# A change to a kernel

A Trainium2 kernel in Tile. Each change is traced through the code before it is run; then its result is given, and at the end why.

## The inputs

From the reference program:

~~~python
D_MODEL = 1024
BATCH = 1
SEQ = 1024
DEPTH = 1
CHUNK = 64
SUB = 16
N_SUB = CHUNK // SUB
EPS = 1e-6
A_HEADS = 8
A_DK = 128
A_KEY = A_HEADS * A_DK
A_DV = D_MODEL // A_HEADS
B_HEADS = 4
B_KEY = D_MODEL // 2
B_DK = B_KEY // B_HEADS
B_DV = D_MODEL // B_HEADS
B_RANK = 16
B_GATE_NORM = 16.0
C_HEADS = 8
C_DK = 128
C_KEY = C_HEADS * C_DK
C_DV = D_MODEL // C_HEADS
C_CONV = 4
C_QKV = 2 * C_KEY + D_MODEL
D_FF = 4 * D_MODEL
N_BRANCH = 3
SPLITS = (A_KEY, A_KEY, D_MODEL, D_MODEL,
          B_KEY, B_KEY, D_MODEL, B_RANK, D_MODEL,
          C_QKV, C_HEADS, C_HEADS, D_MODEL,
          N_BRANCH * D_MODEL)
N_IN = 2 * A_KEY + 2 * D_MODEL + 2 * B_KEY + 2 * D_MODEL + B_RANK + C_QKV + 2 * C_HEADS + D_MODEL + N_BRANCH * D_MODEL
_first_inputs = first_inputs
_narrow_inputs = first_inputs
D_MIX = D_MODEL
HEAD_DIM = 64
A_WIDTH = 3 * D_MIX // 8
A_HEADS_2 = A_WIDTH // HEAD_DIM
A_BLOCK = 128
B_WIDTH = 3 * D_MIX // 8
B_HEADS_2 = B_WIDTH // HEAD_DIM
def setup_inputs(seed=0):
    out = dict(first_inputs(seed))
    for name, value in second_inputs(seed + 1).items():
        if name != "x":
            out[name + "_2"] = value
    return out
def setup_inputs(seed=0):
    import zlib
    import numpy as np
    out = dict(_drawn_inputs(seed))
    spreads = {}
    factors = {'norm_mix_g_2': 8.0,
     'a_v_norm_g_2': 8.0,
     'a_spatial_w_2': 2.679,
     'a_spatial_b_2': 8.0,
     'b_conv_b_2': 8.0,
     'b_rg_w_2': 8.0,
     'b_rg_b_2': 64.0,
     'b_ig_w_2': 7.202,
     'b_ig_b_2': 64.0,
     'b_lambda_2': 4.785,
     'c_a_re_2': 64.0,
     'c_a_im_2': 39.048,
     'c_log_dt_2': 6.667,
     'c_b_re_2': 58.112,
     'c_b_im_2': 59.992,
     'c_c_re_2': 57.696,
     'c_c_im_2': 60.248,
     'c_glu_w_2': 7.092,
     'c_glu_b_2': 8.0,
     'mix_out_norm_g_2': 8.0,
     'norm_ffn_g_2': 8.0,
     'router_group_w_2': 4.708,
     'router_group_b_2': 8.0,
     'router_expert_w_2': 5.799,
     'router_expert_b_2': 64.0,
     'expert_w_gate_2': 4.708,
     'expert_w_up_2': 4.353,
     'expert_w_down_2': 4.366,
     'final_norm_g_2': 8.364}
    for name, (base, spread) in spreads.items():
        noise = np.random.default_rng([zlib.crc32(name.encode()), seed]).standard_normal(out[name].shape)
        drawn = base * np.exp(spread * noise) if base else spread * noise
        out[name] = jnp.asarray(drawn.astype(out[name].dtype))
    for name, factor in factors.items():
        out[name] = (out[name] * factor).astype(out[name].dtype)
    return out
~~~

## The kernel

This version passes the check below. Parts that the changes do not touch are left out, as marked.

~~~python
import math
from contextlib import ExitStack
import concourse.bass as bass
import concourse.tile as tile
from concourse import mybir
from concourse._compat import with_exitstack
import concourse._compat as _compat
def _quiet(msg, *args, **kwargs):
    pass
_compat.warn_once_per_call_stack = _quiet
_compat.log.warn_once_per_call_stack = _quiet
F32 = mybir.dt.float32
# ... lines 13 to 16 left out
OP = mybir.AluOpType
# ... lines 18 to 24 left out
T = 1024
D = 1024
NT = 8
EPS = 1e-6
PASSES = ((0, 0), (0, 1), (1, 0))
ORDER = [4 * g + j for j in range(4) for g in range(4)]
def bcast_rows(ap, n, parts=128):
    return bass.AP(tensor=ap.tensor, offset=ap.offset, ap=[[0, parts], [1, n]])
class Kern:
    PRI, PRC = 4000, 8000
    AHEAD = 6
    W_Q0, W_LV, W_S, W_FI, W_T, W_H, W_BI = 2.79, 2.35, 1.0, 4.5, 1.69, 1.6, 40.0
    W_FL, W_PC, W_R, W_FB, W_F0, W_D = 13.26, 16.93, 1.0, 21.76, 18.6, 5.0
    B_RAW, B_TE, LATE, B_RW, B_HL, ROUTE, EARLY = 2, 2, 2, 7, 10, 4, 6
    T_B, LEAD = 1, 3
    def __init__(s, ctx, tc, A, out, dbg):
        s.ctx, s.tc, s.nc, s.A, s.out, s.dbg = ctx, tc, tc.nc, A, out, dbg or {}
        s.clk = 0.0
        s.cst = ctx.enter_context(tc.tile_pool(name="cst", bufs=1))
# ... lines 44 to 51 left out
    def pool(s, name, side=None):
        return s.tc.tile_pool(name=name, bufs=1, side=side, reuse_waits="tile")
# ... lines 54 to 60 left out
    def psd(s):
        return s.pp.tile([128, 512], F32, name="pd", tag="pd", bufs=4)
    def psl(s):
        return s.pp.tile([128, 512], F32, name="pl", tag="pl", bufs=2)
    def pss(s):
        return s.pp.tile([128, 512], F32, name="ps", tag="ps", bufs=1)
    def pst(s):
        return s.pp.tile([128, 512], F32, name="pt", tag="pt", bufs=1)
    def consts(s):
        nc, cst = s.nc, s.cst
        with s.pool("cw") as w:
# ... lines 72 to 83 left out
            s.ident = cst.tile([128, 128], F32, name="ident")
# ... lines 85 to 105 left out
    def rsqrt(s, out, in_, scale, eps, n):
        nc = s.nc
        nc.vector.tensor_scalar(out, in_, scale, eps, op0=OP.mult, op1=OP.add)
        nc.gpsimd.tensor_tensor(out, out, s.mhalf[:, :n], op=OP.pow)
# ... lines 110 to 112 left out
    def piece(s, parts, k, at=None):
# ... lines 114 to 188 left out
    def drive(s, blocks, queues):
        cur, state = None, [None] * len(queues)
        while True:
            best, moved = None, False
            for n, q in enumerate(queues):
# ... lines 194 to 197 left out
                st = state[n]
# ... lines 199 to 240 left out
    def phase0(s, hT):
        nc, A = s.nc, s.A
# ... lines 243 to 255 left out
        for t in range(NT):
            nxt = norm(t + 1) if t < NT - 1 else None
# ... lines 258 to 264 left out
        nc, tc, A = s.nc, s.tc, s.A
# ... lines 266 to 285 left out
        free = s.free = dict(ic=4, ia=3, G=2, Gc=1, V=1)
# ... lines 287 to 289 left out
        on = s.on
# ... lines 291 to 379 left out
        nc, A, cst = s.nc, s.A, s.c1
# ... lines 381 to 407 left out
        s.on = {}
# ... lines 409 to 412 left out
    def small1(s, hT, w_in, QB):
        nc, A, cst, wk = s.nc, s.A, s.c1, s.wk
# ... lines 415 to 450 left out
        nc.scalar.activation(u, u, AF.Exp, scale=-1.0)
# ... lines 452 to 481 left out
        rw = s.wc.tile([64, 256], F32, name="rw", tag="oc", bufs=1)
# ... lines 483 to 487 left out
    def decay_b(s):
        nc, A, wk = s.nc, s.A, s.wk
# ... lines 490 to 493 left out
        for h in range(4):
# ... lines 495 to 497 left out
            for th in range(2):
# ... lines 499 to 501 left out
                mn.append(wk.tile([128, 512], F32, name="gmn", tag="tmp2", bufs=2))
# ... lines 503 to 554 left out
    def gla(s, qkf, key, j, vc, dv, gc, osc, first, flush):
        nc, wk, flag, free = s.nc, s.wk, s.flag, s.free
# ... lines 557 to 642 left out
        V = s.V
        S = None
        n = 512 // dv
        last = key == ("B", 3)
# ... lines 647 to 677 left out
        V = wk.tile([128, 8, 256], F32, name="V", tag="V", bufs=1)
# ... lines 679 to 736 left out
        nc.scalar.activation(acc, R, AF.Copy, scale=s.cw[:, 3, ci:ci + 1])
# ... lines 738 to 770 left out
    def prep_c(s, P):
# ... lines 772 to 778 left out
        be = s.wc.tile([128, 8, 128], F32, name="be", tag="be", bufs=1)
# ... lines 780 to 799 left out
        kT = s.wc.tile([128, T], F32, name="kT", tag="wc", bufs=3)
        for g in range(2):
            pt = s.pst()
            for c in range(4):
                s.tr(pt[:, c * 128:(c + 1) * 128], Kt[:, 4 * g + c], s.ident)
# ... lines 805 to 807 left out
        for dst, rhs in ((be, kT), (E, q)):
            for g in range(2):
                ps = s.pst()
                for c in range(4):
                    x = slice((4 * g + c) * 128, (4 * g + c + 1) * 128)
# ... lines 813 to 816 left out
            if dst is be:
                for b in range(4):
                    x = slice(32 * b, 32 * b + 32)
                    nc.scalar.dma_start(s.nb_d.rearrange("(c b) (j i) -> b j c i", b=4, i=32)[b], be[x, :, x])
        nc.vector.tensor_mul(q, q, br.rearrange("p c i -> p (c i)"))
        P.update(Kt=Kt, kT=kT, N=be, Q=E)
    def prep_v(s, P):
# ... lines 824 to 826 left out
        for g in range(2):
            pt = s.pst()
            for c in range(4):
                s.tr(pt[:, c * 128:(c + 1) * 128], v[:, (4 * g + c) * 128:(4 * g + c + 1) * 128], s.ident)
# ... lines 831 to 852 left out
    def inverse(s, P):
        nc, wk = s.nc, s.wk
        Y, N = s.Y, P["N"]
        for b in range(4):
            x = slice(32 * b, 32 * b + 32)
# ... lines 858 to 862 left out
        for g in range(2):
            pt = s.pst()
            for c in range(4):
                s.tr(pt[:, c * 128:(c + 1) * 128], Y[:, 4 * g + c], s.ident)
# ... lines 867 to 869 left out
        for a in (0, 64):
            b = a + 32
            xa, xb = slice(a, a + 32), slice(b, b + 32)
            ps = s.pst()
# ... lines 874 to 879 left out
            ps = s.pst()
# ... lines 881 to 886 left out
            if a == 0:
                ps = s.pst()
# ... lines 889 to 894 left out
        lo, up = slice(0, 64), slice(64, 128)
        ps = s.pst()
# ... lines 897 to 901 left out
        ps = s.pst()
# ... lines 903 to 907 left out
    def chain_c(s, P, flush):
# ... lines 909 to 926 left out
        for c in range(8):
            x = slice(c * 128, (c + 1) * 128)
            if c % 4 == 0:
                oc = s.wc.tile([128, 512], F32, name="oc", tag="oc", bufs=1)
            pb = s.pst()
# ... lines 932 to 948 left out
            mm(po, P["Q"][:, c], vn, stop=S is None)
# ... lines 950 to 971 left out
    def gain(s, pool, name):
        g = pool.tile([128, D], F32, name="gain", tag="gain", bufs=2)
        s.nc.scalar.dma_start(g, bcast_rows(s.A[name], D))
        return g
    def residual(s, pool, row, x_src, x_dst, gpost, gnext, hT, t, hr=2):
        nc = s.nc
        xt = pool.tile([128, D], F32, name="xr", tag="xr", bufs=2)
        nc.sync.dma_start(xt, x_src.rearrange("(t p) d -> t p d", p=128)[t])
        h = pool.tile([128, D], F32, name="hr", tag="hr", bufs=hr)
        st = pool.tile([128, 4], F32, name="st", tag="st", bufs=4)
        nc.scalar.activation(h, row, AF.Square, accum_out=st[:, 0:1])
        nc.vector.tensor_mul(row, row, gpost)
        s.rsqrt(st[:, 1:2], st[:, 0:1], 1.0 / D, EPS, 1)
        nc.vector.scalar_tensor_tensor(xt, row, st[:, 1:2], xt, op0=OP.mult, op1=OP.add)
        nc.sync.dma_start(x_dst.rearrange("(t p) d -> t p d", p=128)[t], xt)
        nc.scalar.activation(h, xt, AF.Square, accum_out=st[:, 2:3])
        s.rsqrt(st[:, 3:4], st[:, 2:3], 1.0 / D, EPS, 1)
        nc.vector.scalar_tensor_tensor(h, xt, st[:, 3:4], gnext, op0=OP.mult, op1=OP.mult)
        s.to_T(h, hT[t // 4], t % 4)
    def phase2(s, yT_d, x1_d):
        nc, tc, A = s.nc, s.tc, s.A
# ... lines 993 to 995 left out
        with s.pool("pw", "right") as pw, s.pool("p2") as pl:
            yT = s.yT
            W = []
            for k in range(8):
                for kw in {0: (0, 1, 2, 3), 4: (4, 5, 6, 7)}.get(k, ()):
                    W.append([s.piece([w[:, kw:kw + 1, nh * 512:(nh + 1) * 512]], 1,
                                      (pw, "wo", 13) if 2 * kw + nh < 13 else None) for nh in range(2)])
# ... lines 1003 to 1009 left out
            for t in range(8):
                o1 = pl.tile([128, D], F32, name="o1", tag="o1", bufs=3)
                ps = [s.psd(), s.psd()]
                for k in range(8):
                    for nh in range(2):
                        for i, (a, b) in enumerate(PASSES):
                            nc.tensor.matmul(ps[nh], yT[t // 4][:, a, k, (t % 4) * 128:(t % 4) * 128 + 128],
                                             W[k][nh][:, b, 0], start=(k == 0 and i == 0),
                                             stop=(k == 7 and i == 2))
                for nh in range(2):
                    nc.scalar.copy(o1[:, nh * 512:(nh + 1) * 512], ps[nh])
# ... lines 1021 to 1024 left out
    def phase3(s, hT, x1_d, x2_d):
        nc, tc, A = s.nc, s.tc, s.A
        up, down = A["w_up"][0], A["w_down"][0]
        dv = down.rearrange("(f p) n -> p f n", p=128)
        hN = [None, None]
        with s.pool("p3", "right") as pl, s.pool("p3a") as pa:
            ups = {}
            def expand(fb, at=(None,) * 4):
                U = ups[fb] = {}
                def ev(n, th, ps):
                    if th == 0:
                        U[n] = pl.tile([128, 2, T], F32R, name="uT", tag="uT", bufs=s.LATE * 2)
                    x = slice(th * 512, (th + 1) * 512)
# ... lines 1038 to 1043 left out
            def contract(fbs, P, t, nh):
                ps = s.psd()
# ... lines 1046 to 1052 left out
                o = acc[:, t, nh * 512:(nh + 1) * 512]
# ... lines 1054 to 1058 left out
            def rows(fb, nh, at=None):
                return [s.piece([dv[:, 2 * fb + k:2 * fb + k + 1, nh * 512:(nh + 1) * 512]], 1, at)
# ... lines 1061 to 1064 left out
            acc = pa.tile([128, 8, D], F32, name="acc")
            for fb in range(16 - s.LATE):
                if fb > 1:
                    s.dense_ch(hT, *expand(fb))
                for nh in range(2):
                    P = rows(fb, nh)
                    for t in range(8):
                        contract([fb], [P], t, nh)
# ... lines 1073 to 1078 left out
            with s.pool("p3b") as pb:
                gp = s.gain(pb, "ln_mlp_post")
                gn = s.gain(pb, "norm_mix_g_2")
                P = [[rows(fb, nh, (pb, "wd", 4 * s.LATE - 2) if nh == 0 or fb < 15 else None)
                      for fb in late] for nh in range(2)]
                for t in range(8):
                    for nh in range(2):
                        contract(late, P[nh], t, nh)
# ... lines 1087 to 1098 left out
    def s5_tables(s, pl):
        nc, A, cst = s.nc, s.A, s.cst
        V = nc.vector
# ... lines 1102 to 1107 left out
        pt = s.pst()
        for i in range(3):
            nc.tensor.transpose(pt[:, i * 8:(i + 1) * 8], src[:, i].rearrange("q g p -> q (g p)"),
                                s.ident[:8, :8])
        k = pl.tile([128, 20, 8], F32, name="s5k")
        V.tensor_copy(k[:, 0:3], pt[:, :24].rearrange("p (a q) -> p a q", a=3))
        are, aim, dt = k[:, 0], k[:, 1], k[:, 2]
# ... lines 1115 to 1118 left out
        V.tensor_scalar(t, th, 0.15915494309189535, None, op0=OP.mult)
        V.tensor_scalar(t, t, 12582912.0, None, op0=OP.add)
        V.tensor_scalar(t, t, 12582912.0, None, op0=OP.subtract)
# ... lines 1122 to 1125 left out
        nc.scalar.activation(sh, th, AF.Sin, scale=0.5)
        nc.scalar.activation(em, ex, AF.Tanh, scale=0.5)
        nc.scalar.activation(t, ex, AF.Exp)
        V.scalar_tensor_tensor(em, t, 1.0, em, op0=OP.add, op1=OP.mult)
        s.r8 = cst.tile([128, 8], F32, name="r8")
        nc.scalar.activation(s.r8, ex, AF.Exp, scale=8.0)
        V.tensor_mul(c1, sh, sh)
        V.tensor_scalar(c1, c1, -2.0, None, op0=OP.mult)
        P = pl.tile([128, 2, 9, 8], F32, name="s5P")
        re1, im1 = k[:, 14], k[:, 15]
        V.scalar_tensor_tensor(re1, c1, 1.0, em, op0=OP.add, op1=OP.mult)
        V.tensor_add(re1, re1, c1)
        V.scalar_tensor_tensor(im1, em, 1.0, sn, op0=OP.add, op1=OP.mult)
# ... lines 1139 to 1155 left out
        for n in (1, 2, 4):
            lo, hi = slice(1, n + 1), slice(n + 1, 2 * n + 1)
# ... lines 1158 to 1160 left out
        B = pl.tile([128, 4, 8, 16], F32, name="s5B")
# ... lines 1162 to 1173 left out
        pt = s.pst()
        for i in range(2):
            nc.tensor.transpose(pt[:, i * 128:(i + 1) * 128], Cn[:, i].rearrange("p g m -> p (g m)"),
                                s.ident)
# ... lines 1178 to 1195 left out
        for i in range(2):
            for g in range(2):
                pt = s.pst()
                for q in range(4):
                    nc.tensor.transpose(pt[:, q * 128:(q + 1) * 128],
                                        W[:, i, 4 * g + q].rearrange("p t c -> p (t c)"), s.ident)
# ... lines 1202 to 1205 left out
        for g4 in range(4):
            ps = s.psl()
            for gi in range(4):
                g = g4 * 4 + gi
                gg, q = divmod(g, 8)
                x = slice(gg * 64, gg * 64 + 64)
# ... lines 1212 to 1247 left out
    def phase4(s, hT, x2_d, x3_d, hn_d, next_pools):
        nc, tc, A = s.nc, s.tc, s.A
        pl = s.p4
        w = A["w_in_2"][0]
        GELU = AF.Gelu_apprx_tanh
        def t4(name):
            return pl.tile([128, T], F32, name=name, tag="q4", bufs=17)
# ... lines 1255 to 1277 left out
        nc.scalar.activation(z[:, 0], z[:, 0], AF.Exp, scale=-1.0)
# ... lines 1279 to 1300 left out
        def ev_b(base):
            def ev(n, th, ps):
                i = base + n
                x = slice(th * 512, (th + 1) * 512)
# ... lines 1305 to 1319 left out
        hs.append(s.rglru(pl, t4, bx[2], 2, cw, cb, rgb, igb, m4, gw))
        s.dense_ch(hT, s.wcols(w, (1280, 256)), ev_b(4))
        for m in range(3):
            nc.vector.tensor_mul(hs[m], hs[m], bg[m])
            yB.append(hs[m])
        yC = fin_c(dcol, glb)
        uv = {}
        def ev_a(base):
            def ev(n, th, ps):
                i = base + n
# ... lines 1330 to 1336 left out
        for g in range(2):
            pt = s.pst()
            for h in range(3):
                nc.tensor.transpose(pt[:, h * 128:(h + 1) * 128], ws[:, 3 * g + h], s.ident)
# ... lines 1341 to 1349 left out
        nc.scalar.dma_start(gv, bcast_rows(A["a_v_norm_g_2"], 384))
# ... lines 1351 to 1354 left out
        for b in range(8):
            pt = s.pst()
            for m in range(3):
                nc.tensor.transpose(pt[:, m * 128:(m + 1) * 128], uv[m][:, b * 128:(b + 1) * 128], s.ident)
            sq = pl.tile([128, 512], F32, name="vsq", tag="q2", bufs=3)
            nc.scalar.activation(sq[:, :384], pt[:, :384], AF.Square, accum_out=sv[:, b, 0:1])
            s.rsqrt(sv[:, b, 1:2], sv[:, b, 0:1], 1.0 / 384, EPS, 1)
# ... lines 1362 to 1366 left out
        for m in range(3):
            u = uv[3 + m]
            for g in range(2):
                ps = s.psl()
# ... lines 1371 to 1380 left out
            yA.append(u)
        s.project(t4, e9, yA, yB, yC, x2_d, x3_d, hn_d, next_pools)
    def rglru(s, pl, t4, x, m, cw, cb, rgb, igb, m4, gw):
        nc = s.nc
        c1 = slice(m, m + 1)
        xc = t4("xc")
        nc.vector.tensor_scalar(xc, x, cw[:, 3, c1], cb[:, 0, c1], op0=OP.mult, op1=OP.add)
        for i in range(1, 4):
            nc.vector.scalar_tensor_tensor(xc[:, i:], x[:, :T - i], cw[:, 3 - i, c1], xc[:, i:],
                                           op0=OP.mult, op1=OP.add)
        a, b = t4("lra"), t4("lrb")
        for th in range(2):
            xx = slice(th * 512, (th + 1) * 512)
            pr = s.psl()
            nc.tensor.matmul(pr, gw[:, 0, m], xc[:, xx], start=True, stop=True)
            pi = s.psl()
            nc.tensor.matmul(pi, gw[:, 1, m], xc[:, xx], start=True, stop=True)
            t = pl.tile([128, 512], F32, name="lrt", tag="q2", bufs=3)
            nc.scalar.activation(t, pr, AF.Tanh, scale=0.5, bias=rgb[:, 0, c1])
            ti = pl.tile([128, 512], F32, name="lri", tag="q2", bufs=3)
            nc.scalar.activation(ti, pi, AF.Tanh, scale=0.5, bias=igb[:, 0, c1])
            nc.vector.scalar_tensor_tensor(b[:, xx], ti, 1.0, xc[:, xx], op0=OP.add, op1=OP.mult)
            nc.scalar.activation(ti, t, AF.Tanh, scale=m4[:, c1], bias=m4[:, c1])
            nc.scalar.activation(a[:, xx], t, AF.Exp, scale=m4[:, c1], bias=m4[:, c1])
            nc.vector.tensor_mul(t, a[:, xx], a[:, xx])
            nc.vector.scalar_tensor_tensor(t, t, 1.0, ti, op0=OP.add, op1=OP.mult)
            nc.scalar.activation(t, t, AF.Sqrt, scale=-0.25)
# ... lines 1408 to 1410 left out
    def s5_front(s, pl, t4, e, cx):
        nc = s.nc
        V = nc.vector
# ... lines 1414 to 1421 left out
        for st in range(8):
            nc.scalar.dma_start(X[(7 - st) * 16:(8 - st) * 16], src[st])
# ... lines 1424 to 1430 left out
        for i in range(2):
            for g4 in range(2):
                ps = s.psl()
# ... lines 1434 to 1451 left out
        V.tensor_tensor_scan(U[0], Rf, a, 0.0, op0=OP.mult, op1=OP.add)
        V.tensor_tensor_scan(U[1], Rf, b, 0.0, op0=OP.mult, op1=OP.add)
        S = []
        for i in range(2):
            o = (a, b)[i]
            ov = o.rearrange("p (q n) -> p q n", q=8)
            z0, z1 = (Z[0], Z[1]) if i == 0 else (Z[1], Z[0])
            v3 = lambda x: x.rearrange("p (q n) -> p q n", q=8)[:, :, :127]
            nc.gpsimd.memset(ov[:, :, 0:1], 0.0)
            V.tensor_mul(v3(t), v3(z1), v3(U[1]))
            V.tensor_mul(ov[:, :, 1:], v3(z0), v3(U[0]))
            V.tensor_tensor(ov[:, :, 1:], ov[:, :, 1:], v3(t), op=OP.subtract if i == 0 else OP.add)
            S.append(ov)
        def back(dcol, glb):
# ... lines 1466 to 1469 left out
            for st in range(8):
                nc.scalar.dma_start(Tt[(7 - st) * 16:(8 - st) * 16, :, st * 16:],
                                    s.k_d[:, :, :(8 - st) * 16])
            y_d = s.dr.tile([8, 16, 16, 128], F32, name="s5y_d")
            for g4 in range(4):
                ps = s.psl()
                for gi in range(4):
# ... lines 1477 to 1479 left out
                    x = slice(gg * 64, gg * 64 + 64)
# ... lines 1481 to 1491 left out
            for g in range(2):
# ... lines 1493 to 1501 left out
                yg.append(yc)
            out = []
            for n in range(2):
                y = t4("s5out")
                yv = y.rearrange("p (n s) -> p s n", s=8)
                for th in range(2):
                    xx = slice(th * 512, (th + 1) * 512)
                    ps = s.psl()
# ... lines 1510 to 1513 left out
                    nc.scalar.activation(tt, ps, AF.Tanh, scale=0.5, bias=glb[:, 0, n:n + 1])
# ... lines 1515 to 1518 left out
                out.append(y)
            return out
        yield back
    def project(s, t4, e9, yA, yB, yC, x2_d, x3_d, hn_d, next_pools):
        nc, tc, A, pl = s.nc, s.tc, s.A, s.p4
        V = nc.vector
# ... lines 1525 to 1533 left out
        nc.scalar.dma_start(rb[:, 0:4], bcast_rows(A["router_group_b_2"], 4))
        nc.scalar.dma_start(rb[:, 4:20], bcast_rows(A["router_expert_b_2"], 16))
# ... lines 1536 to 1540 left out
        V.tensor_reduce(fold, s.ident.rearrange("p (j c) -> p c j", j=4)[:, :20], axis=AX.X, op=OP.add)
# ... lines 1542 to 1546 left out
        def normed(Y, k0, scale, mul):
            acc = t4("ysq")
            for i, y in enumerate(Y):
                q = t4("ysq") if i else acc
                nc.scalar.activation(q, y, AF.Square)
                if i:
                    nc.gpsimd.tensor_add(acc, acc, q)
            ps = s.pss()
# ... lines 1555 to 1558 left out
            s.rsqrt(r, ps[:, :8], scale, EPS, 8)
            if mul != 1.0:
                V.tensor_scalar(r, r, mul, None, op0=OP.mult)
            for k, y in enumerate(Y, k0):
                for th in range(2):
                    x = slice(th * 512, (th + 1) * 512)
                    hi = yT[th][:, 0, k]
                    nc.scalar.activation(hi, y[:, x], AF.Copy, scale=g[:, k:k + 1])
                    V.scalar_tensor_tensor(yT[th][:, 1, k], y[:, x], g[:, k:k + 1], hi.bitcast(F32),
                                           op0=OP.mult, op1=OP.subtract)
# ... lines 1569 to 1574 left out
        def partial(ks, r):
            for cb in range(4):
                x = slice(cb * 256, (cb + 1) * 256)
                acc = [s.psd() for _ in range(4)]
                for kk in (ks[:2], ks[2:]):
                    if not kk:
                        continue
# ... lines 1582 to 1593 left out
        for t in range(8):
            o1.append(t4("o1"))
# ... lines 1596 to 1601 left out
        for k in range(3):
            for nh in range(2):
                raw = s.wp.tile([128, 512], F32, name="wr", tag="wr", bufs=2)
                nc.sync.dma_start(raw, w[:, k, nh * 512:(nh + 1) * 512])
                s.split(PA[k][:, nh], raw, 512)
        gn = t4("gn")
        nc.scalar.dma_start(gn, bcast_rows(A["norm_ffn_g_2"], D))
        s.route_consts()
        H = {}
        def norm(t):
            with tc.high_priority(s.PRI):
                x = o1[t]
                nc.sync.dma_start(x3_d.rearrange("(t p) d -> t p d", p=128)[t], x)
                ss = pl.tile([128, 1], F32, name="st", bufs=3)
                h = t4("hr")
                nc.scalar.activation(h, x, AF.Square, accum_out=ss)
                s.rsqrt(rn[:, t:t + 1], ss, 1.0 / D, EPS, 1)
                V.scalar_tensor_tensor(h, x, rn[:, t:t + 1], gn, op0=OP.mult, op1=OP.mult)
                nc.sync.dma_start(hn_d.rearrange("(t p) d -> t p d", p=128)[t], h)
        def turn(t):
            with tc.high_priority(s.PRI):
                x, hT = o1[t], t4("hnT").rearrange("p (k t) -> p k t", k=8)
                for gg in range(2):
                    pt = s.psl()
                    for k in range(4):
                        nc.tensor.transpose(pt[:, k * 128:(k + 1) * 128],
                                            x[:, (4 * gg + k) * 128:(4 * gg + k + 1) * 128], s.ident)
                    nc.scalar.copy(hT[:, 4 * gg:4 * gg + 4], pt.rearrange("p (k t) -> p k t", k=4))
            H[t] = hT
        L = {}
        def logits(t):
            with tc.high_priority(s.PRI):
                ps = s.psd()
# ... lines 1635 to 1640 left out
        def logits_sum(t):
            with tc.high_priority(s.PRI):
                ps = s.psd()
# ... lines 1644 to 1659 left out
        with tc.manual_schedule(engines={PE}):
            for t in range(10):
                if t < 8:
                    x = o1[t]
                    for nh in range(2):
                        ps = s.psd()
                        for k in range(3):
                            for i, (a, b) in enumerate(PASSES):
                                nc.tensor.matmul(ps, lhs(t, a, k), PA[k][:, nh, b],
                                                 start=(k == 0 and i == 0), stop=(k == 2 and i == 2))
                        add(x[:, nh * 512:(nh + 1) * 512], ps, rA, t)
                        if nh == 0 and t >= 2:
# ... lines 1672 to 1677 left out
                if 1 <= t <= 8:
                    turn(t - 1)
# ... lines 1680 to 1685 left out
    def route_consts(s):
        nc, mo = s.nc, s.mo
        def iota(name, n, pattern, base, mul):
            t = mo.tile([128, n], F32, name=name)
            nc.gpsimd.iota(t, pattern=pattern, base=base, channel_multiplier=mul,
                           allow_small_or_imprecise_dtypes=True)
            return t
        s.iof = iota("iof", 128, [[1, 128]], 0, 0)
        s.tokf = iota("tokf", 16, [[1024, 2], [128, 8]], 1, 1).rearrange("p (i t) -> p i t", i=2)
# ... lines 1695 to 1697 left out
    def route(s, lg, lo, hi, tl):
        nc, tc = s.nc, s.tc
        V = nc.vector
# ... lines 1701 to 1705 left out
        def first_max(x, mx, oh):
# ... lines 1707 to 1710 left out
            V.tensor_tensor(oh, i4, sc1[:, :, None].to_broadcast([128, n, 4]), op=OP.is_equal)
# ... lines 1712 to 1718 left out
        V.tensor_reduce(gw, ge, axis=AX.X, op=OP.add)
# ... lines 1720 to 1742 left out
        ps = s.pss()
# ... lines 1744 to 1746 left out
        if hi == 8:
            nc.tensor.matmul(ps[:, 128:144], s.ones, C[:, n], start=True, stop=True,
                             skip_group_check=True)
            s.cnt = s.mo.tile([128, 17], I32, name="cnt")
            V.tensor_copy(s.cnt[:, :16], ps[:, 128:144])
            mx = tl("cmx", 1)
            V.tensor_reduce(mx, ps[:, 128:144], axis=AX.X, op=OP.max)
            V.tensor_copy(s.cnt[:, 16:17], mx)
# ... lines 1755 to 1772 left out
        if lo == 0:
            s.table = s.pst()
        tb, rows = s.table[:, :128], []
        for i in range(2):
            HP = tl("HP", n, 128)
            HQ = tl("HQ", n, 128)
            rows.append(HP)
            for t in range(n):
                o = i * n + t
                (nc.gpsimd if o % 2 else V).tensor_scalar(HP[:, t], s.iof, dc[:, 0, o:o + 1], None,
                                                          op0=OP.is_equal)
                V.tensor_scalar(HQ[:, t], s.iof, dc[:, 1, o:o + 1], s.tokf[:, i, lo + t:lo + t + 1],
                                op0=OP.is_equal, op1=OP.mult)
# ... lines 1786 to 1788 left out
            s.slots = s.mo.tile([128, 128], I32, name="slots")
# ... lines 1790 to 1793 left out
        V.tensor_scalar(m1, p, 1.0, None, op0=OP.add)
# ... lines 1795 to 1797 left out
        for i in range(2):
            HG = tl("HG", n, 128)
            for t in range(n):
                nc.gpsimd.tensor_scalar(HG[:, t], s.iof, dc[:, 1, i * n + t:i * n + t + 1],
                                        s.gate[:, i, lo + t:lo + t + 1], op0=OP.is_equal, op1=OP.mult)
                nc.tensor.matmul(s.table[:, 128:256], rows[i][:, t], HG[:, t], start=False,
                                 stop=(hi == 8 and i == 1 and t == n - 1), skip_group_check=True)
        if hi == 8:
            s.gslot = s.mo.tile([128, 128], F32, name="gslot")
            nc.scalar.copy(s.gslot, s.table[:, 128:256])
    def half(s, e, f, r, after=None):
        rows = lambda name: s.A[name][0][e].rearrange("(k p) n -> p k n", p=128)
        t = s.rw.tile([128, 4, 512], F32, name="half", tag="rw", bufs=s.B_RW)
# ... lines 1811 to 1821 left out
    def load(s, n, after=None):
        while len(s.halves) < min(n, 96):
            u, r = divmod(len(s.halves), 2)
            s.halves.append(s.half(ORDER[u // 3], u % 3, r, after))
    def moe(s, hn_d, x3_d):
        nc, tc, A = s.nc, s.tc, s.A
        V = nc.vector
        NB = 3
        with s.pool("me") as pl:
            ia = pl.tile([128, 128], I32, name="ia")
            ifull = pl.tile([128, 128], I32, name="ifull")
            for v, m in ((ifull, T - 1), (ia, 3 * T - 1)):
                V.tensor_single_scalar(v, s.slots, m, op=OP.bitwise_and)
            XG = [pl.tile([128, D], F32, name=f"xg{b}") for b in range(NB)]
            XT = [pl.tile([128, 2, 8, 128], F32R, name=f"xT{b}") for b in range(NB)]
            EH = [pl.tile([128, 2, 4, 128], F32R, name=f"ehT{b}") for b in range(NB)]
            ET = [pl.tile([128, 256], F32, name=f"et{b}") for b in range(NB)]
            YO = [pl.tile([128, D], F32, name=f"yo{b}") for b in range(2)]
            W = []
            BANKS = [s.psd() for _ in range(4)] + [s.pss(), s.pst()]
            def fetch(e, b, full=False, to=None):
                o = 8 * e + b
                nc.gpsimd.indirect_dma_start(
                    out=XG[b if to is None else to], out_offset=None, in_=hn_d,
                    in_offset=bass.IndirectOffsetOnAxis(ap=(ifull if full else ia)[:, o:o + 1], axis=0),
                    **({} if full else dict(bounds_check=T - 1, oob_is_err=False)))
            def turn(b, gs=(0, 1)):
                x, xT = XG[b], XT[b]
                for g in gs:
                    pt = s.psl()
                    for k in range(4):
                        nc.tensor.transpose(pt[:, k * 128:(k + 1) * 128],
                                            x[:, (4 * g + k) * 128:(4 * g + k + 1) * 128], s.ident)
                    pv = pt.rearrange("p (k t) -> p k t", k=4)
                    hi = xT[:, 0, 4 * g:4 * g + 4]
                    nc.scalar.copy(hi, pv)
                    V.tensor_sub(xT[:, 1, 4 * g:4 * g + 4], pv, hi.bitcast(F32))
            def split_of(x):
                w = pl.tile([128, 2, 2, 512], F32R, name="hl", tag="hl", bufs=s.B_HL)
                nc.scalar.copy(w[:, 0], x)
                V.tensor_sub(w[:, 1], x, w[:, 0].bitcast(F32))
                return w
            def step():
                n = len(W)
                if n < 192:
                    W.append(split_of(s.halves[n // 2][:, n % 2 * 2:n % 2 * 2 + 2]))
            def products(ps, lhs, w, i, first, last):
                for n, (a, c) in enumerate(PASSES):
                    nc.tensor.matmul(ps, lhs[:, a], w[i // 2][:, c, i % 2], start=first and n == 0,
                                     stop=last and n == 2)
            def gate_up(b, w, f, step=lambda: None):
                ps = BANKS[f] if b == 0 else BANKS[3 + b]
                for k in range(8):
                    if k % 2 == 0:
                        step()
                    products(ps, XT[b][:, :, k], w, k, k == 0, k == 7)
                    if f == 1 and k == s.LEAD:
                        turned(b, 0)
                g, x, t = ps[:, :256], ps[:, 256:], ET[b]
                nc.scalar.activation(t, g, AF.Tanh, scale=0.5)
                V.scalar_tensor_tensor(t, t, 1.0, g, op0=OP.add, op1=OP.mult)
                V.scalar_tensor_tensor(t, t, 0.5, x, op0=OP.mult, op1=OP.mult)
            def turned(b, f):
                pt = s.psl()
                pv = pt[:, :256].rearrange("p (k t) -> p k t", k=2)
                for k in range(2):
                    nc.tensor.transpose(pv[:, k], ET[b][:, k * 128:(k + 1) * 128], s.ident)
# ... lines 1889 to 1895 stand in the diff
                    if n % 2 == 0:
                        step()
                    products(Q[nh], EH[b][:, :, k], w, 2 * k + nh, k == 0, k == 3)
                    if n == s.T_B:
# ... lines 1900 to 1907 stand in the diff
                    out=x3_d, out_offset=bass.IndirectOffsetOnAxis(ap=ia[:, o:o + 1], axis=0),
                    in_=yo, in_offset=None, bounds_check=T - 1, oob_is_err=False, compute_op=OP.add)
            def more(c, fn):
                with tc.If(c > 128):
                    fn(1)
                    with tc.If(c > 256):
                        fn(2)
            def rest(q, b, c):
                if b == 8:
# ... lines 1917 to 1934 stand in the diff
                    fetch(ORDER[0], b, True)
                s.load(s.B_RW, XG[0])
                turn(0)
                c = count(0)
# ... lines 1939 to 1944 stand in the diff
                    for f in range(3):
                        u = 3 * q + f
                        if f == 0 and q < 15:
                            for b in range(NB):
                                fetch(ORDER[q + 1], b)
# ... lines 1950 to 1957 stand in the diff
                            if f == 0 and q < 15:
                                c1 = count(q + 1)
                        else:
                            if q < 15:
# ... lines 1962 to 1991 stand in the diff
        x1_d, x2_d, x3_d, hn_d = (dt(n, T, D) for n in ("x1_d", "x2_d", "x3_d", "hn_d"))
        with ExitStack() as ds:
            s.c1 = ds.enter_context(s.pool("c1"))
            s.consts()
            s.wp = ds.enter_context(s.pool("wp"))
            s.hp = ds.enter_context(s.pool("hp"))
            yT_d = s.phase1()
            s.second(ds, yT_d, x1_d, x2_d, x3_d, hn_d)
    def second(s, ds, yT_d, x1_d, x2_d, x3_d, hn_d):
        with ExitStack() as es:
            s.mo = es.enter_context(s.pool("mo", "right"))
            hT = s.phase2(yT_d, x1_d)
            hT = s.phase3(hT, x1_d, x2_d)
            s.halves = []
            s.x3v = x3_d.rearrange("(t p) d -> p t d", p=128)
            def next_pools():
                ds.close()
                s.rw = es.enter_context(s.pool("rwa"))
                s.load(s.EARLY)
# ... lines 2011 to 2017 stand in the diff
    "w_up", "w_down", "norm_mix_g_2", "w_in_2", "a_v_norm_g_2", "a_spatial_w_2", "a_spatial_b_2",
    "b_conv_w_2", "b_conv_b_2", "b_rg_w_2", "b_rg_b_2", "b_ig_w_2", "b_ig_b_2", "b_lambda_2", "c_a_re_2",
    "c_a_im_2", "c_log_dt_2", "c_b_re_2", "c_b_im_2", "c_c_re_2", "c_c_im_2", "c_d_2", "c_glu_w_2",
    "c_glu_b_2", "mix_out_norm_g_2", "w_out_2", "norm_ffn_g_2", "router_group_w_2", "router_group_b_2",
    "router_expert_w_2", "router_expert_b_2", "expert_w_gate_2", "expert_w_up_2", "expert_w_down_2",
    "final_norm_g_2",
]
def kernel(**inputs):
    import numpy as _np
    import concourse.bacc as _bacc
    from concourse.bass_utils import run_bass_kernel_spmd as _run
    nc = _bacc.Bacc("TRN2", target_bir_lowering=False, num_devices=1)
    arrays, args = {}, {}
    for name in _INS:
        a = _np.ascontiguousarray(inputs[name])
        arrays[f"in_{name}_dram"] = a
        args[name] = nc.dram_tensor(f"in_{name}_dram", a.shape, mybir.dt.from_np(a.dtype),
                                    kind="ExternalInput").ap()
    out = nc.dram_tensor("out_0_dram", (1, T, D), F32, kind="ExternalOutput").ap()
    with tile.TileContext(nc, schedule_with_timeline_sim=True) as tc:
        with ExitStack() as ctx:
            Kern(ctx, tc, args, out[0], None).main()
    r = _run(nc, [arrays], core_ids=[0])
    return r.results[0]["out_0_dram"]
~~~

## The check

Each version is built for the chip and then run in the instruction-level simulator with its race detector on. The run must end, and the outputs must be finite and agree with the reference within bounds. A version can fail by a data race, a semaphore race, a deadlock, NaN or inf, wrong values, a read of memory that it has not written, or a refusal by the build. The simulator fills memory that was never written with NaN and refuses most reads of bytes that still belong to an earlier tile. Tile gives a tile its slot at its first write; tiles of one tag take their slots in the order in which the code first writes them, while other ready work may be reordered; a deadlock over slots is found when the kernel is built.

## Change 1, to the kernel above

~~~diff
--- before.py
+++ after.py
@@ -1889,7 +1889,7 @@
                 hi = EH[b][:, 0, 2 * f:2 * f + 2]
                 nc.scalar.copy(hi, pv)
                 V.tensor_sub(EH[b][:, 1, 2 * f:2 * f + 2], pv, hi.bitcast(F32))
-            def down(b, w, e, o, step=lambda: None, between=()):
+            def down(b, w, e, o, step=lambda: None, between=(), tail=False):
                 Q = BANKS[2:4] if b == 0 else BANKS[4:6]
                 between = list(between)
                 for n, (k, nh) in enumerate(((0, 0), (1, 0), (0, 1), (1, 1), (2, 0), (3, 0), (2, 1), (3, 1))):
@@ -1900,8 +1900,10 @@
                         turned(b, 1)
                     if n > s.LEAD and between:
                         between.pop(0)()
+                o += 8 * e
+                if tail:
+                    return Q, o
                 yo = YO[b % 2]
-                o += 8 * e
                 nc.scalar.activation(yo[:, :512], Q[0], AF.Copy, scale=s.gslot[:, o:o + 1])
                 V.tensor_scalar(yo[:, 512:], Q[1], s.gslot[:, o:o + 1], None, op0=OP.mult)
                 nc.gpsimd.indirect_dma_start(
@@ -1917,18 +1919,102 @@
                     return
                 with tc.If(c > 128 * b):
                     e = ORDER[q]
-                    fetch(e, b, to=0)
-                    turn(0)
+                    fetch(e, b, to=1)
+                    turn(1)
                     for f in range(3):
                         w = []
                         for r in range(2):
                             x = s.half(e, f, r)
                             w += [split_of(x[:, 2 * i:2 * i + 2]) for i in range(2)]
                         if f < 2:
-                            gate_up(0, w, f)
+                            gate_up(1, w, f)
                         else:
-                            down(0, w, e, b)
+                            down(1, w, e, b)
                     rest(q, b + 1, c)
+            def others():
+                with tc.If(most > 128 * NB):
+                    for q in range(16):
+                        rest(q, NB, count(q))
+                s.gf = s.rw.tile([128, 2, D], F32, name="half", tag="rw", bufs=s.B_RW)[:, 0]
+                nc.sync.dma_start(s.gf, bcast_rows(A["final_norm_g_2"], D))
+                s.x3 = []
+                for i in range(4):
+                    s.x3.append(s.rw.tile([128, 2, D], F32, name="half", tag="rw", bufs=s.B_RW))
+                    for t in range(2):
+                        nc.sync.dma_start(s.x3[i][:, t], s.x3v[:, 2 * i + t])
+                o = 8 * ORDER[15]
+                st = pl.tile([128, 1], F32, name="st0")
+                V.tensor_copy(st, ia[:, o:o + 1])
+                alltok = XG[1]
+                nc.gpsimd.iota(alltok, pattern=[[1, T]], base=0, channel_multiplier=0,
+                               allow_small_or_imprecise_dtypes=True)
+                sel = pl.tile([128, 2, 2, 512], F32R, name="hl", tag="hl", bufs=s.B_HL)
+                s.sel = sel[:, 0].rearrange("p a n -> p (a n)")
+                V.tensor_scalar(s.sel, alltok, st, None, op0=OP.is_equal)
+            def final(Q, o):
+                ov = s.out.rearrange("(t p) d -> t p d", p=128)
+                xs = [s.x3[t // 2][:, t % 2] for t in range(8)]
+                y = pl.tile([128, 2, 2, 512], F32R, name="hl", tag="hl", bufs=s.B_HL)
+                P = [None] * 8
+                banks = lambda t: ((s.psl(), s.psl()), (s.pss(), s.pst()), (s.psd(), s.psd()),
+                                   (s.psd(), s.psd()))[t % 4]
+                AHEAD, PRE = (0, 1, 4, 6), 2
+                def old(t):
+                    P[t] = banks(t)
+                    if t in AHEAD:
+                        for nh in range(2):
+                            nc.tensor.matmul(P[t][nh], s.ident, xs[t][:, nh * 512:(nh + 1) * 512],
+                                             start=True, stop=False)
+                for t in range(PRE):
+                    old(t)
+                g = s.gslot[:, o:o + 1]
+                for nh in range(2):
+                    nc.scalar.activation(y[:, 0, nh], Q[nh], AF.Copy, scale=g)
+                    V.scalar_tensor_tensor(y[:, 1, nh], Q[nh], g, y[:, 0, nh].bitcast(F32),
+                                           op0=OP.mult, op1=OP.subtract)
+                st = [pl.tile([128, 4], F32, name=f"st{t}") for t in range(8)]
+                q = [XG[2]] * 8
+                def sums(t):
+                    for nh in range(2):
+                        for a in range(2):
+                            nc.tensor.matmul(P[t][nh], s.sel[:, t * 128:(t + 1) * 128], y[:, a, nh],
+                                             start=t not in AHEAD and a == 0, stop=a == 1)
+                def squares(t):
+                    z = st[t]
+                    if t in AHEAD:
+                        for nh in range(2):
+                            nc.scalar.activation(q[t][:, nh * 512:(nh + 1) * 512], P[t][nh], AF.Square,
+                                                 accum_out=z[:, nh:nh + 1])
+                    else:
+                        for nh in range(2):
+                            x = xs[t][:, nh * 512:(nh + 1) * 512]
+                            V.tensor_add(x, x, P[t][nh])
+                        nc.scalar.activation(q[t], xs[t], AF.Square, accum_out=z[:, 0:1])
+                def scale(t):
+                    z, x = st[t], xs[t]
+                    if t in AHEAD:
+                        V.tensor_add(z[:, 0:1], z[:, 0:1], z[:, 1:2])
+                    s.rsqrt(z[:, 2:3], z[:, 0:1], 1.0 / D, EPS, 1)
+                    return z, x
+                def out(t):
+                    z, x = st[t], xs[t]
+                    if t in AHEAD:
+                        for nh in range(2):
+                            c = slice(nh * 512, (nh + 1) * 512)
+                            V.scalar_tensor_tensor(x[:, c], P[t][nh], z[:, 2:3], s.gf[:, c],
+                                                   op0=OP.mult, op1=OP.mult)
+                    else:
+                        V.scalar_tensor_tensor(x, x, z[:, 2:3], s.gf, op0=OP.mult, op1=OP.mult)
+                    nc.sync.dma_start(ov[t], x)
+                for t in range(8):
+                    if t >= PRE:
+                        old(t)
+                    sums(t)
+                    squares(t)
+                    if t:
+                        out(t - 1)
+                    scale(t)
+                out(7)
             count = lambda q: nc.values_load(s.cnt[0:1, ORDER[q]:ORDER[q] + 1], min_val=0, max_val=1024)
             with tc.manual_schedule(engines={POOL, PE, ACT, DVE}):
                 for b in range(NB):
@@ -1939,6 +2025,7 @@
                 more(c, turn)
                 for n in range(s.B_HL - 4):
                     step()
+                most = nc.values_load(s.cnt[0:1, 16:17], min_val=0, max_val=1024)
                 for q in range(16):
                     e = ORDER[q]
                     nxt = [lambda: turn(0, (0,)), lambda: turn(0, (1,))] if q < 15 else ()
@@ -1950,8 +2037,14 @@
                         w = W[4 * u:4 * u + 4]
                         if f < 2:
                             gate_up(0, w, f, step)
+                        elif q < 15:
+                            down(0, w, e, 0, step, nxt)
                         else:
-                            down(0, w, e, 0, step, nxt)
+                            more(c, lambda b: down(b, w, e, b))
+                            kept = down(0, w, e, 0, tail=True)
+                            others()
+                            final(*kept)
+                            continue
                         s.load(2 * u + s.B_HL // 2 + s.B_RW)
                         if f < 2:
                             more(c, lambda b: gate_up(b, w, f))
@@ -1962,30 +2055,6 @@
                                 more(c1, turn)
                             more(c, lambda b: down(b, w, e, b))
                     c = c1
-                most = nc.values_load(s.cnt[0:1, 16:17], min_val=0, max_val=1024)
-                with tc.If(most > 128 * NB):
-                    for q in range(16):
-                        rest(q, NB, count(q))
-                s.gf = s.rw.tile([128, 2, D], F32, name="half", tag="rw", bufs=s.B_RW)[:, 0]
-                nc.sync.dma_start(s.gf, bcast_rows(A["final_norm_g_2"], D))
-                s.x3 = []
-                for i in range(4):
-                    s.x3.append(s.rw.tile([128, 2, D], F32, name="half", tag="rw", bufs=s.B_RW))
-                    for t in range(2):
-                        nc.sync.dma_start(s.x3[i][:, t], s.x3v[:, 2 * i + t])
-    def last(s):
-        nc = s.nc
-        V = nc.vector
-        with s.pool("p7") as pl:
-            ov = s.out.rearrange("(t p) d -> t p d", p=128)
-            for t in range(8):
-                x = s.x3[t // 2][:, t % 2]
-                q = pl.tile([128, D], F32, name="sq7", bufs=2)
-                st = pl.tile([128, 2], F32, name="st7", bufs=4)
-                nc.scalar.activation(q, x, AF.Square, accum_out=st[:, 0:1])
-                s.rsqrt(st[:, 1:2], st[:, 0:1], 1.0 / D, EPS, 1)
-                V.scalar_tensor_tensor(x, x, st[:, 1:2], s.gf, op0=OP.mult, op1=OP.mult)
-                nc.scalar.dma_start(ov[t], x)
     def main(s):
         nc, tc = s.nc, s.tc
         dt = lambda n, *sh: s.dr.tile(list(sh), F32, name=n)
@@ -2011,7 +2080,6 @@
             with s.pool("p4e", "right") as s.p4e, s.pool("p4", "right") as s.p4:
                 s.phase4(hT, x2_d, x3_d, hn_d, next_pools)
             s.moe(hn_d, x3_d)
-            s.last()
 _INS = [
     "x", "ln_mix_pre", "ln_mix_post", "ln_mlp_pre", "ln_mlp_post", "w_in", "hgrn_lb_logits", "gla_w_gk",
     "gla_b_gk", "gdn_conv", "gdn_a_log", "gdn_dt_bias", "hgrn_onorm", "gla_onorm", "gdn_onorm", "w_out",
~~~

### Trace

1. Hunks, in the diff's order.
- `down` gains `tail`: `o += 8 * e` moves up, and `return Q, o` skips the evacuation and the scatter.
- `rest` goes from buffer set 0 to set 1: XG[1], XT[1], ET[1], EH[1], YO[1], and BANKS[4] and [5] in place of BANKS[0] to [3].
- `others()` holds the overflow loop, the loads of gf and x3 (tag "rw"), `st0`, an iota into XG[1], and `sel` (tag "hl").
- `final()` adds `y` (tag "hl"), new PSUM tiles (pl, ps, pt, pd), `st0` to `st7`, scratch XG[2], and output DMAs on sync.
- `most` is loaded before the q loop.
- The branch at q=15, f=2 runs blocks 1 and 2, then block 0 with `tail`, then `others`, `final` and `continue`.
- `last` and its pool p7 go, with the call.

2. `continue` skips `s.load`, and the tail call, made without `step`, drops the steps of unit u=47. Are weights missing? The class line sets B_RW=7 and B_HL=10. Before the loop `range(s.B_HL - 4)` gives 6 steps, and each unit takes 4. After u=0 there are 10. After u=46 there would be 6+188=194, capped at 192 by `if n < 192`. Unit 47 slices W[188:192], which exists. `s.load(2*u+5+7)` reaches 96 at u=42. Nothing is missing.

3. Block order at q=15: `more(c, lambda b: down(b, w, e, b))` precedes `down(0, ..., tail=True)`. `c` is count(15), set by `c = c1` after q=14. Blocks 1 and 2 use BANKS[4:6], EH[b] and YO[b % 2]; block 0 uses BANKS[2:4] and EH[0]. Both read the same four hl tiles, none of which is replaced until `others`. EH[0] columns 0:2 come from `turned(0, 0)` in gate_up f=1, and columns 2:4 from `turned(b, 1)` at n=T_B=1, before k=2 at n=4. The swap is sound.

4. Q must survive `others`. Does `rest` touch BANKS[2] or [3]? `gate_up(1, ...)` takes `BANKS[3 + b]` = BANKS[4] for f=0 and f=1, `down(1, ...)` takes BANKS[4:6], and `turn`/`turned` take psl. With set 0, as before, `down` would have overwritten Q, so the move to 1 is what keeps it. XG[1] holds finite rows, because the opening `fetch(ORDER[0], b, True)` covers every b in range(NB). EH[1] is filled inside the same iteration by both `turned` calls. Untouched.

5. PSUM slots: `banks` builds all four pairs on every call, eight tiles, and keeps one pair. Do the six unused tiles hold slots? A slot is given at the first write and those six are never written, so no. For the kept pairs:
- t=0: two psl; the earlier psl tiles are read out.
- t=1: pss and pst, freed once BANKS[4] and [5] have had their last access in `others`.
- t=2: two psd. BANKS[0] and [1] were last read at u=45 and u=46.
- t=3: two psd, needing BANKS[2] and [3], whose last readers are the `y` lines, issued before `sums(0)`.

6. The second round, as a possible cycle. `old(4)` writes psl on PE and needs P[0] free; P[0]'s last reader is `out(0)`, issued in trip t=1. That waits on `scale(0)`, `squares(0)` and `sums(0)`, all earlier on their engines. `sums(5)` needs P[1], whose last reader `out(1)` is in trip 2. `old(6)` needs two psd, freed by the additions in `squares(2)`; P[7] takes those freed by `squares(3)`. Each wait points to an earlier trip, so manual order on PE, ACT, DVE and POOL makes no cycle.

7. Accumulation flags. For t in (0,1,4,6) `old` writes the identity product with `start=True, stop=False`, and `sums` has `start=t not in AHEAD and a == 0`, False, with stop at a=1. For t=2 the first of the two products starts. Every half has its own bank, so the Trainium skill's rule on PSUM, that a first matmul clears the written bits of its whole bank, harms no open group. Identity and x3 are fp32 while sel and y are F32R; each matmul has a matching pair, and the add is in fp32 PSUM.

8. Selection matrix. `o = 8 * ORDER[15]`: ORDER[15] is 15, so o=120, the same as `o += 8 * e` with b=0. ia is `slots & 3071`, which drops bit 1024, the second choice's mark from `tokf`. Do empty slots match a token? The scatter relies on `bounds_check=T - 1` to discard them, so their ia lies above 1023, and the iota runs 0 to 1023: no column equals it. Every value is exact in fp32. Output row is token t*128+m, since `s.sel[:, t*128:(t+1)*128]` is the stationary operand, transposed by the product. Only `sel[:, 0]` is written and only it is read.

9. Values. `y[:, 0]` is the rounded Q·g and `y[:, 1]` the remainder, so the two products with 0 or 1 restore the row nearly exactly. This replaces the scatter-add of that one block. For non-AHEAD t, x + P is stored, then squared and scaled; for AHEAD t, P already holds the sum, and the two half sums are added into `z[:, 0:1]`. Each column read was written: z0 and z1 by accum_out, z2 by rsqrt.

10. Is x3 read before the remaining scatters land? The sync loads of `s.x3v` are traced after the scatters of blocks 1 and 2 and of `rest`; they read x3_d, the tensor those scatters write as `out=x3_d`, so Tile orders them. The tail block is not scattered, so it is counted once.

11. Reused SBUF. XG[1] may have a pending fetch from q=14; iota writes the same tile and is ordered after it. The next writer there is nothing. XG[2] is scratch for ACT alone. `st0` occurs twice, [128,1] and then [128,4]; if they share a slot, the first's last reader is the `s.sel` line, long before `squares(0)` writes. The five rw tiles fit in 7 slots, and sel and y fit in 10 once W[188:192] are read. No stale read appears.

12. Operand rules. The DVE lines `V.scalar_tensor_tensor(y[:, 1, nh], Q[nh], g, ...)`, `V.tensor_add(x, x, P[t][nh])` and the AHEAD one in `out` each take one PSUM tensor, within the Trainium skill's limit of one PSUM tensor input. GPSIMD sees only SBUF: iota into XG[1] and pow on z. SBUF inputs all start at partition 0. All matmul outputs are 512 fp32, one bank.

13. Space: the visible tiles of "me" and "rw" come to 143,360 + 57,344 = 200,704 bytes; mo and cst are partly left out, so no total can be formed. Growth is eight or nine tiny tiles, a few hundred bytes.

14. Weighing: no step produced a fault. The riskiest access is the PSUM tile for t=3 taken from the kept Q banks, closed by the `y` lines standing before `sums(0)`; next is Q across `others`, closed by `gate_up(1, w, f)` and `down(1, w, e, b)`. Left unknown are the builder's view of an fp32 and F32R mix in one group and the unseen part of the space sum. Forecast: it passes.

Verdict before the run: it passes the check (chance of passing: 82 in 100).

### Result

The version passed the check. It also gave the right result on a Trainium2 chip.

## Why change 1 passed

A near version deadlocked:

~~~text
DeadlockException: Deadlock detected!
Tile hl_33184 (needed by I-33148, BassTileConditionalBlock from kernel.py::1936) is waiting for a slot of tag 'hl' (without tag= or offset=, a tile's tag is its name) of pool 'me' (bufs=10); only 4 of that tag's slots are held (by hl_32897, hl_32906, hl_32974, hl_32983), but this control-flow block can't start until as many are free as its body uses.
If the tiles on a line above must be live at the same time, raise bufs= for their tag or give some of them another tag.
  line 2105, in kernel: with tile.TileContext(nc, schedule_with_timeline_sim=True) as tc:
~~~

From that version to this one:

~~~diff
--- before.py
+++ after.py
@@ -1890,5 +1890,5 @@
                 nc.scalar.copy(hi, pv)
                 V.tensor_sub(EH[b][:, 1, 2 * f:2 * f + 2], pv, hi.bitcast(F32))
-            def down(b, w, e, o, step=lambda: None, between=(), tail=()):
+            def down(b, w, e, o, step=lambda: None, between=(), tail=False):
                 Q = BANKS[2:4] if b == 0 else BANKS[4:6]
                 between = list(between)
@@ -1903,6 +1903,5 @@
                 o += 8 * e
                 if tail:
-                    tail[0](Q, o)
-                    return
+                    return Q, o
                 yo = YO[b % 2]
                 nc.scalar.activation(yo[:, :512], Q[0], AF.Copy, scale=s.gslot[:, o:o + 1])
@@ -2043,6 +2042,7 @@
                         else:
                             more(c, lambda b: down(b, w, e, b))
+                            kept = down(0, w, e, 0, tail=True)
                             others()
-                            down(0, w, e, 0, tail=(final,))
+                            final(*kept)
                             continue
                         s.load(2 * u + s.B_HL // 2 + s.B_RW)
~~~

The weak place is the `hl` tag: `bufs=s.B_HL` gives 10 slots. At q=15, f=2 the four tiles `W[188:192]` are still to be read by `down(0, ...)`. `others()` opens with `with tc.If(most > 128 * NB)`, whose body calls `rest`, and each level of it makes 3 × 2 × 2 = 12 `split_of` tiles, more than 10, so the body needs all ten.

The rule comes from the message: a control-flow block "can't start until as many are free as its body uses". It counts even if the branch is never taken.

The near version called `others()` and only then `down(0, w, e, 0, tail=(final,))`. Four slots were held, by hl_32897, hl_32906, hl_32974 and hl_32983, likely `W[188:192]`. Their readers came after the block in manual order, so block I-33148, likely that `If`, could never start.

Here `kept = down(0, w, e, 0, tail=True)` stands first. Its products read all four tiles, their slots are released, and the block can start. `return Q, o` lets `final(*kept)` wait until after `others()`. The sums in Q survive because `rest` now uses `gate_up(1, w, f)` and `down(1, w, e, b)`, which touch only `BANKS[4:6]`. The earlier kernel ran the `If` after the whole q loop, with those tiles already read.

The trace in hindsight. The forecast was right. Step 4 closed the survival of Q across `others`, which the kept result needs. Step 11 says sel and y fit "once W[188:192] are read", and step 3 that the four hl tiles are not replaced until `others`; neither counts the overflow block's own demand of 12 tiles per level on 10 slots, so the deadlock risk closed only by the order noted.

Step 8 on empty slots rested on left-out lines that fill `s.slots`. Step 13 formed no total. The passing run settles both doubts of step 14 for the build and the simulated check: the fp32 and F32R mix in one group, and space. The chip run gave the right result as well.

To carry over. When work is moved across a Tile conditional block, count for each tag the slots the block's whole body uses against those still held by tiles whose readers come later in the manual order; a branch not taken still counts.
